# A change to a kernel

A Trainium2 kernel in Tile. Each change is traced through the code before it is run; then its result is given, and at the end why.

## The inputs

From the reference program:

~~~python
D_MODEL = 1024
BATCH = 1
SEQ = 512
DEPTH = 1
CHUNK = 64
Q_BLOCK = 128
EPS = 1e-6
D_MIX = D_MODEL
M_HEADS = 4
M_WIDTH = D_MIX // 2
M_HEAD_DIM = M_WIDTH // M_HEADS
CONV_WIDTH = 4
A_HEADS = 4
A_WIDTH = D_MIX - M_WIDTH
A_HEAD_DIM = A_WIDTH // A_HEADS
A_QK_DIM = A_HEAD_DIM // 2
IN_SIZES = (2 * M_WIDTH, M_WIDTH, M_WIDTH, M_HEADS, M_HEADS, A_WIDTH, A_WIDTH, A_WIDTH)
IN_COLS = sum(IN_SIZES)
IN_SPLITS = tuple(int(s) for s in np.cumsum(IN_SIZES)[:-1])
N_GROUPS = 4
EXPERTS_PER_GROUP = 8
N_EXPERTS = N_GROUPS * EXPERTS_PER_GROUP
TOP_K = 2
D_EXPERT = D_MODEL // 2
MOE_BLOCK = 256
PLE_DIM = 256
MIX_WIDTH = D_MODEL
POOL_WIDTH = MIX_WIDTH // 2
POOL_WINDOWS = (2, 4, 8, 16)
N_POOL_GROUPS = len(POOL_WINDOWS)
POOL_GROUP = POOL_WIDTH // N_POOL_GROUPS
HEAD_DIM = 64
ATTN_WIDTH = MIX_WIDTH - POOL_WIDTH
N_Q_HEADS = ATTN_WIDTH // HEAD_DIM
N_KV_HEADS = 2
GQA_GROUP = N_Q_HEADS // N_KV_HEADS
KV_WIDTH = N_KV_HEADS * HEAD_DIM
WINDOW = 128
BLOCK = 128
def setup_inputs(seed=0):
    out = dict(first_inputs(seed))
    for name, value in second_inputs(seed + 1).items():
        if name != "x":
            out[name + "_2"] = value
    return out
def setup_inputs(seed=0):
    import zlib
    import numpy as np
    out = dict(_drawn_inputs(seed))
    spreads = {}
    factors = {'norm1_w': 2.843,
     'b_igate': 64.0,
     'conv_b': 4.494,
     'm_norm_w': 3.349,
     'q_norm_w': 5.755,
     'k_norm_w': 4.75,
     'lambda_q1': 5.272,
     'a_norm_w': 3.881,
     'norm2_w': 3.847,
     'b_group': 6.177,
     'b_expert': 4.472,
     'attn_sinks_2': 200.0,
     'ln1_b_2': 2.889,
     'ln2_b_2': 3.154,
     'b_ple_gate_2': 8.0}
    for name, (base, spread) in spreads.items():
        noise = np.random.default_rng([zlib.crc32(name.encode()), seed]).standard_normal(out[name].shape)
        drawn = base * np.exp(spread * noise) if base else spread * noise
        out[name] = __import__('jax').numpy.asarray(drawn.astype(out[name].dtype))
    for name, factor in factors.items():
        out[name] = (out[name] * factor).astype(out[name].dtype)
    return out
~~~

## The kernel

This version passes the check below. Parts that the changes do not touch are left out, as marked.

~~~python
import math
from contextlib import ExitStack
import concourse.bass as bass
import concourse.tile as tile
from concourse import mybir
from concourse._compat import with_exitstack
F32 = mybir.dt.float32
F32R = mybir.dt.float32r
I32 = mybir.dt.int32
U32 = mybir.dt.uint32
AF = mybir.ActivationFunctionType
ALU = mybir.AluOpType
AX = mybir.AxisListType
PSUM = bass.MemoryType.PSUM
S, D = 512, 1024
NT = 4
EPS = 1e-6
BIG = 1e30
WB = 2112
LAMBDA_INIT = 0.8 - 0.6 * math.exp(0.0)
@with_exitstack
def hybrid_moe_block(ctx: ExitStack, tc: tile.TileContext, A, out):
    nc = tc.nc
    V, P, T, G = nc.vector, nc.scalar, nc.tensor, nc.gpsimd
    def bcast(ap, n, offset=0):
        return bass.AP(tensor=ap.tensor, offset=ap.offset + offset, ap=[[0, 128], [1, n]])
    const = ctx.enter_context(tc.tile_pool(name="const", bufs=1))
    small = ctx.enter_context(tc.tile_pool(name="small", bufs=4))
    big = ctx.enter_context(tc.tile_pool(name="big", bufs=3))
    psp = ctx.enter_context(tc.tile_pool(name="psp", bufs=2, space=PSUM))
    slots = ctx.enter_context(tc.tile_pool(name="slots", bufs=1, side="right"))
    NSLOT = 11
    RO = (10, 0, 1, 2, 4, 3, 5, 6, 7, 8, 9)
    def slot(i, dt=F32):
        return slots.tile([128, WB], dt, name=f"slot{i}", tag=f"s{i}")
    cur = {"raw": (0, 1), "hi": (2, 3), "lo": (4, 5), "n": 0}
    NPS = {"mm": 3, "sc": 2, "pt": 2, "po": 1}
    def bank(tag, shape=(128, 512)):
        return psp.tile(list(shape), F32, name=f"ps_{tag}", tag=tag, bufs=NPS[tag])
    def big_tile(shape, dt, name):
        return big.tile(shape, dt, name=name, tag="b16", bufs=3)
    def wload(parts, nk, n):
        raw = slot(cur["raw"][cur["n"] % 2])
        rv = raw[:, :nk * n].rearrange("p (k n) -> p k n", k=nk)
        o = 0
        for src, c, *ks in parts:
            if ks:
                nc.sync.dma_start(rv[:, ks[0]:ks[1]], src)
            else:
                nc.sync.dma_start(rv[:, :, o:o + c], src)
                o += c
        return rv
    def wsplit(rv, nk, n):
        hi = slot(cur["hi"][cur["n"] % 2], F32R)
        lo = slot(cur["lo"][cur["n"] % 2], F32R)
        cur["n"] += 1
        hv = hi[:, :nk * n].rearrange("p (k n) -> p k n", k=nk)
        lv = lo[:, :nk * n].rearrange("p (k n) -> p k n", k=nk)
        for h in range(2):
            s = slice(nk // 2 * h, nk // 2 * (h + 1))
            P.activation(hv[:, s], rv[:, s], AF.Copy)
            V.tensor_tensor(lv[:, s], rv[:, s], hv.bitcast(F32)[:, s], op=ALU.subtract)
        return hv, lv
    def wblock(parts, nk=8, n=256):
        return wsplit(wload(parts, nk, n), nk, n)
    def mm3(ps, lh, ll, rh, rl, first=True, last=True):
        seq = list(zip(lh, rh)) + list(zip(lh, rl)) + list(zip(ll, rh))
        for i, (a, b) in enumerate(seq):
            T.matmul(ps, a, b, start=first and i == 0, stop=last and i == len(seq) - 1)
    def rsqrt(dst, xh, n):
        t = small.tile([128, n], I32, name=f"rsi{n}")
        V.tensor_scalar(t, xh.bitcast(I32), 1, None, op0=ALU.logical_shift_right)
        y = small.tile([128, n], F32, name=f"rsy{n}")
        V.tensor_scalar(y.bitcast(I32), t, -1.0, 1593268703.0, op0=ALU.mult, op1=ALU.add)
        a = small.tile([128, n], F32, name=f"rsa{n}")
# ... lines 76 to 82 left out
    def run_all(*gens):
        gens = [iter(g) for g in gens]
        while gens:
            gens = [g for g in gens if next(g, StopIteration) is not StopIteration]
    x_in = A["x"].rearrange("o (t p) d -> p (o t) d", p=128)
    w_in = A["w_in"].rearrange("o (k p) n -> p (o k) n", p=128)
    es1 = ExitStack()
    pA = es1.enter_context(tc.tile_pool(name="pA", bufs=1))
    esx = ExitStack()
    px = esx.enter_context(tc.tile_pool(name="px", bufs=2))
    xts = []
    n1row = px.tile([128, D], F32, name="n1row", bufs=1)
    for t in range(NT):
        xt = px.tile([128, D], F32, name="xt", bufs=4)
        nc.sync.dma_start(xt, x_in[:, t])
        xts.append(xt)
        if t == 0:
            nc.scalar.dma_start(n1row, bcast(A["norm1_w"], D))
    def wi(c0, n):
        return [(w_in[:, :, c0:c0 + n], n)]
    C_MV, C_MO, C_G, C_AQ, C_AK, C_AV = 1024, 1536, 2048, 2056, 2568, 3080
    jp = const.tile([128, 128], I32)
    G.iota(jp, pattern=[[1, 128]], base=0, channel_multiplier=-1)
    ident = const.tile([128, 128], F32)
# ... lines 107 to 111 left out
    def half_ms(ss, n, eps):
        ms = small.tile([128, 1], F32, name="ms")
        V.tensor_scalar(ms, ss, 0.5 / n, 0.5 * eps, op0=ALU.mult, op1=ALU.add)
        return ms
    def turn(src, t, dh, dl, nch=8, c0=0):
        for j in range(0, nch, 4):
            pt = bank("pt", (128, 4, 128))
            for c in range(4):
                T.transpose(pt[:, c], src[:, (j + c) * 128:(j + c + 1) * 128], ident)
            ts = slice(t * 128, (t + 1) * 128)
            P.activation(dh[:, c0 + j:c0 + j + 4, ts], pt, AF.Copy)
            V.tensor_tensor(dl[:, c0 + j:c0 + j + 4, ts], pt, dh.bitcast(F32)[:, c0 + j:c0 + j + 4, ts], op=ALU.subtract)
    for t in range(NT):
        xn = px.tile([128, D], F32, name="xn")
        ss = small.tile([128, 1], F32, name="ss")
        P.activation(xn, xts[t], AF.Square, accum_out=ss)
        rs = small.tile([128, 1], F32, name="rs")
# ... lines 129 to 134 left out
    wk = es1.enter_context(tc.tile_pool(name="wk", bufs=2, reuse_waits="tile"))
    tri_incl = pA.tile([128, 128], F32)
    V.tensor_scalar(tri_incl, jp, 0.0, None, op0=ALU.is_ge)
    tri_strict = const.tile([128, 128], F32)
    V.tensor_scalar(tri_strict, jp, 0.0, None, op0=ALU.is_gt)
    ones = const.tile([128, 128], F32)
    V.memset(ones, 1.0)
    maskadd = pA.tile([128, 128], F32)
    V.tensor_scalar(maskadd, jp, 0.0, -BIG, op0=ALU.is_lt, op1=ALU.mult)
    NR = 56
    vrow = pA.tile([NR, 128], F32)
    VC = {}
# ... lines 147 to 157 left out
    cols = const.tile([128, NR], F32)
    def col(nm, i=0):
        c = VC[nm] + i
        return cols[:, c:c + 1]
    lam4 = pA.tile([128, 4, 64], F32)
    for i, nm in enumerate(("lambda_q1", "lambda_k1", "lambda_q2", "lambda_k2")):
        G.dma_start(lam4[:, i], bcast(A[nm], 64))
    gb = pA.tile([128, 8], F32)
    G.dma_start(gb[:, 0:4], bcast(A["b_igate"], 4))
    G.dma_start(gb[:, 4:8], bcast(A["b_fgate"], 4))
    mnw = pA.tile([128, 128], F32)
    G.dma_start(mnw, bcast(A["m_norm_w"], 128))
    anw = pA.tile([128, 128], F32)
# ... lines 171 to 174 left out
    neglam = const.tile([128, 1], F32)
    le = small.tile([128, 2], F32, name="le")
    lj = small.tile([128, 64], F32, name="lj")
# ... lines 178 to 180 left out
    lx = small.tile([128, 2], F32, name="lx")
    P.activation(lx, le, AF.Exp)
    V.scalar_tensor_tensor(neglam, lx[:, 1:2], LAMBDA_INIT, lx[:, 0:1], op0=ALU.subtract, op1=ALU.subtract)
    wqk = const.tile([128, 1], F32)
    V.scalar_tensor_tensor(wqk, col("q_norm_w"), 0.125, col("k_norm_w"), op0=ALU.mult, op1=ALU.mult)
    V.tensor_scalar(anw, anw, 1.0 - LAMBDA_INIT, None, op0=ALU.mult)
    def tok_proj(w, t, ncol, c0=0):
        hi, lo = w
        ps = bank("mm")
        ts = slice(t * 128, (t + 1) * 128)
        mm3(ps[:, :ncol], [hTh[:, k, ts] for k in range(8)], [hTl[:, k, ts] for k in range(8)],
            [hi[:, k, c0:c0 + ncol] for k in range(8)], [lo[:, k, c0:c0 + ncol] for k in range(8)])
        return ps
    def feat_proj(w, c0):
        hi, lo = w
        ps = bank("mm")
        mm3(ps, [hi[:, k, c0:c0 + 128] for k in range(8)], [lo[:, k, c0:c0 + 128] for k in range(8)],
            [hTh[:, k] for k in range(8)], [hTl[:, k] for k in range(8)])
        return ps
    mv1 = slot(10)[:, :NT * 4 * 129].rearrange("p (t h d) -> p t h d", t=NT, h=4)
    gpre = pA.tile([128, NT, 8], F32)
    V.memset(mv1[:, :, :, 128:129], 1.0)
# ... lines 203 to 205 left out
    def qk_slab(hd, i):
        if hd not in qks:
            qks[hd] = slot(6 + hd)
        return qks[hd][:, i * S:(i + 1) * S]
    def hm_slab(chunk, i):
        pr = (chunk // 2 + 2) % 4
        if pr not in hms:
            hms[pr] = slot(6 + pr, F32R)
        j = 2 * (chunk % 2) + i
        return hms[pr][:, j * S:(j + 1) * S]
    def qk_units(c0, b, is_k, blk=None):
        blk = blk or wblock(wi(c0 + 256 * b, 256))
        qn = []
        for t in range(NT):
            ps = tok_proj(blk, t, 256)
            sq = wk.tile([128, 256], F32, name="sq")
            P.activation(sq, ps[:, :256], AF.Square)
            q = wk.tile([128, 4, 64], F32, name="qn", bufs=5)
            P.activation(q, ps[:, :256].rearrange("p (g d) -> p g d", g=4), AF.Copy)
            ss = small.tile([128, 4], F32, name="qss")
            V.tensor_reduce(ss, sq.rearrange("p (g d) -> p g d", g=4), axis=AX.X, op=ALU.add)
            ms = small.tile([128, 4], F32, name="qms")
            V.tensor_scalar(ms, ss, 0.5 / 64, 0.5 * EPS, op0=ALU.mult, op1=ALU.add)
            rs = small.tile([128, 4], F32, name="qrs")
            rsqrt(rs, ms, 4)
            G.tensor_tensor(q, q, rs[:, :, None].to_broadcast([128, 4, 64]), op=ALU.mult)
            qn.append(q)
            yield
        for h in range(2):
            hd = 2 * b + h
# ... lines 236 to 246 left out
            else:
                aqT[hd] = qk_slab(hd, 0)
                P.activation(aqT[hd], ptf, AF.Copy)
        yield
    def copy_units(c0, b, dst):
        blk = wblock(wi(c0 + 256 * b, 256))
        for t in range(NT):
            ps = tok_proj(blk, t, 256)
            dst(t, b, ps[:, :256])
            yield
    def av_dst(t, b, ps):
        P.activation(av[:, t, 256 * b:256 * b + 256], ps, AF.Copy)
    def mv_dst(t, b, ps):
        P.activation(mv1[:, t, 2 * b:2 * b + 2, :128], ps.rearrange("p (h d) -> p h d", h=2), AF.Copy)
    def mo_units(b):
        n = 256 if b == 0 else 264
        blk = wblock(wi(C_MO + 256 * b, n), n=n)
        for t in range(NT):
            ps = tok_proj(blk, t, n)
            th = wk.tile([128, 256], F32, name="sq")
            P.activation(th, ps[:, :256], AF.Tanh, scale=0.5)
            if b:
                V.tensor_tensor(gpre[:, t], ps[:, 256:264], gb, op=ALU.add)
            V.tensor_scalar(tsg[:, t, 256 * b:256 * b + 256], th, 1.0, None, op0=ALU.add)
            yield
    def diff_units(h):
        po = bank("po", (128, NT, 128))
        r0s = small.tile([128, NT], F32, name="r0s")
        for t in range(NT):
            L = (t + 1) * 128
            ts = slice(t * 128, t * 128 + 128)
            nm = small.tile([128, 2], F32, name="nm")
            sm = small.tile([128, 2], F32, name="sm")
            p = []
            for c in range(2):
# ... lines 282 to 287 left out
                pc = wk.tile([128, S], F32, name=f"p{c}")
                P.activation(pc[:, :L], sc[:, :L], AF.Exp, bias=nm[:, c:c + 1], accum_out=sm[:, c:c + 1])
                p.append(pc)
            yield
            rr = small.tile([128, 2], F32, name="rr")
            V.reciprocal(rr, sm)
            V.tensor_copy(r0s[:, t:t + 1], rr[:, 0:1])
            cc = small.tile([128, 1], F32, name="cc")
# ... lines 296 to 300 left out
            aT = wk.tile([128, 4, 128], F32, name="aT")
# ... lines 302 to 304 left out
        o = wk.tile([128, NT, 128], F32, name="oh")
        V.tensor_tensor(o, po, r0s[:, :, None].to_broadcast([128, NT, 128]), op=ALU.mult)
        yield
        norm_turn(o, anw, EPS, 4 + h)
        yield
    def norm_turn(o, wrow, eps, chunk):
        sq = wk.tile([128, NT, 128], F32, name="nsq", bufs=1)
        P.activation(sq, o, AF.Square)
        ss = small.tile([128, NT], F32, name="qss")
        V.tensor_reduce(ss, sq, axis=AX.X, op=ALU.add)
        ms = small.tile([128, NT], F32, name="qms")
        V.tensor_scalar(ms, ss, 0.5 / 128, 0.5 * eps, op0=ALU.mult, op1=ALU.add)
        rs = small.tile([128, NT], F32, name="qrs")
# ... lines 318 to 327 left out
    gcol = pA.tile([128, NT, 4], F32)
    em = pA.tile([128, NT, 4], F32)
    mrow_d = tc.dram_tile([4, S], F32, name="mrow_d")
    def gates():
        gi = gpre[:, :, 0:4]
        gf = gpre[:, :, 4:8]
        gt = pA.tile([128, 6, NT, 4], F32, name="gt")
        P.activation(gt[:, 0], gf, AF.Abs)
        P.activation(gt[:, 1], gt[:, 0], AF.Exp, scale=-1.0)
        P.activation(gt[:, 2], gt[:, 1], AF.Ln, bias=1.0)
        V.tensor_scalar(gt[:, 3], gf, 0.0, None, op0=ALU.min)
        V.tensor_tensor(gt[:, 3], gt[:, 3], gt[:, 2], op=ALU.subtract)
        pF = bank("sc", (128, NT, 4))
# ... lines 341 to 348 left out
        grow = wk.tile([4, S], F32, name="p0")
        V.tensor_copy(grow, pg)
        Mrow = wk.tile([4, S], F32, name="p1")
# ... lines 352 to 359 left out
    def mlstm_proj_units(h):
        blk = wblock([(w_in[:, :, h * 128:(h + 1) * 128], 128), (w_in[:, :, 512 + h * 128:512 + (h + 1) * 128], 128)])
        for i in range(2):
            ps = feat_proj(blk, 128 * i)
            ch = 4 * i + h
            y = wk.tile([128, S], F32, name=f"mqk{i}", bufs=2)
# ... lines 366 to 370 left out
            th = wk.tile([128, S], F32, name="cth", bufs=1)
            P.activation(th, y, AF.Tanh, scale=0.5)
            V.scalar_tensor_tensor(y, th, 1.0, y, op0=ALU.add, op1=ALU.mult)
            mqk[h, i] = y
            yield
    def mlstm_units(h):
        q, k = mqk[h, 0], mqk[h, 1]
        MB = wk.tile([128, S], F32, name="MB", bufs=2)
        nc.sync.dma_start(MB, bass.AP(tensor=mrow_d.tensor, offset=mrow_d.offset + h * S, ap=[[0, 128], [1, S]]))
        V.tensor_scalar(MB, MB, -1.0, None, op0=ALU.mult)
        dm = wk.tile([128, 4, 128], F32, name="dm", bufs=1)
        V.tensor_tensor(dm, MB.rearrange("p (a b) -> p a b", a=4),
                        maskadd[:, None, :].to_broadcast([128, 4, 128]), op=ALU.add)
        PT = []
        for j in range(NT):
            n = S - 128 * j
            d = wk.tile([128, n], F32, name=f"D{j}", bufs=1)
# ... lines 388 to 392 left out
            V.scalar_tensor_tensor(d, ps[:, :n], 0.25 * 128.0 ** -0.5, d, op0=ALU.mult, op1=ALU.mult)
            PT.append(d)
            yield
        o = wk.tile([128, NT, 128], F32, name="oh")
        for t in range(NT):
# ... lines 398 to 400 left out
            da = small.tile([128, 1], F32, name="da")
            V.tensor_scalar(da, pn[:, 128:129], -1.0, em[:, t, h:h + 1], op0=ALU.mult, op1=ALU.max)
            V.tensor_scalar(da, pn[:, 128:129], da, None, op0=ALU.max)
            rd = small.tile([128, 1], F32, name="rd")
# ... lines 405 to 407 left out
            if t % 2:
                yield
        norm_turn(o, mnw, 4 * EPS, h)
        yield
    run_all(qk_units(C_AQ, 0, False, blk0))
    run_all(qk_units(C_AK, 0, True))
    run_all(copy_units(C_AV, 0, av_dst))
    run_all(diff_units(0), qk_units(C_AQ, 1, False))
    run_all(diff_units(1), qk_units(C_AK, 1, True))
    run_all(copy_units(C_AV, 1, av_dst))
    run_all(diff_units(2), mo_units(1))
    gates()
    run_all(diff_units(3), mo_units(0))
    run_all(copy_units(C_MV, 0, mv_dst))
    run_all(copy_units(C_MV, 1, mv_dst))
    run_all(mlstm_proj_units(0))
    run_all(mlstm_units(0), mlstm_proj_units(1))
    run_all(mlstm_units(1), mlstm_proj_units(2))
    w_out = A["w_out"].rearrange("o (k p) n -> p (o k) n", p=128)
    x1 = big_tile([128, NT, D], F32, "x1")
    def wo_tile(w, ws, ks, t, c0, n):
        ps = bank("mm")
        ts = slice(t * 128, (t + 1) * 128)
        mm3(ps[:, :n], [hmTh[k][:, ts] for k in ks], [hmTl[k][:, ts] for k in ks],
            [w[0][:, i, ws:ws + n] for i in range(len(ks))], [w[1][:, i, ws:ws + n] for i in range(len(ks))])
        xs = x1[:, t, c0:c0 + n]
        V.tensor_tensor(xs, ps[:, :n], xs, op=ALU.add)
    def woA_units():
        for b in range(4):
            w = wblock([(w_out[:, 4:8, 256 * b:256 * b + 256], 256, 0, 4), (w_out[:, 0:2, 256 * b:256 * b + 256], 256, 4, 6)],
                       nk=6, n=256)
            for t in range(NT):
                wo_tile(w, 0, (4, 5, 6, 7, 0, 1), t, 256 * b, 256)
                yield
    run_all(mlstm_units(2), mlstm_proj_units(3))
    nc.sync.dma_start(x1, x_in)
    run_all(mlstm_units(3), woA_units())
    woB = wblock([(w_out[:, 2:4], D)], nk=2, n=D)
    es1.close()
    wg_d = A["w_gate"].rearrange("o e (k p) n -> (o e) p k n", p=128)
    wu_d = A["w_up"].rearrange("o e (k p) n -> (o e) p k n", p=128)
    wd_d = A["w_down"].rearrange("o e (k p) n -> (o e) p k n", p=128)
    chunk_src = []
    for pr in range(16):
        for src in (wg_d, wu_d):
            for kh in range(2):
                for e in (2 * pr, 2 * pr + 1):
                    chunk_src.append(src[e, :, 4 * kh:4 * kh + 4, :])
        for nh in range(2):
            for e in (2 * pr, 2 * pr + 1):
                chunk_src.append(wd_d[e, :, :, 512 * nh:512 * nh + 512])
    chunks = []
    ring = []
    P_PLE = 9
    cap = [12 * P_PLE + NSLOT - 3]
    def next_slot(what, dt=F32):
        ring.append(what)
        return slot(RO[(len(ring) - 1) % NSLOT], dt)
    def load_chunks(at):
        while len(chunks) < min(cap[0], len(chunk_src)) and (len(ring) < NSLOT or ring[-NSLOT] < at):
            c = next_slot(len(chunks))[:, :2048].rearrange("p (k n) -> p k n", k=4)
            nc.sync.dma_start(c, chunk_src[len(chunks)])
            chunks.append(c)
    es_rt = ExitStack()
    prt = es_rt.enter_context(tc.tile_pool(name="prt", bufs=1, reuse_waits="tile"))
    es2 = ExitStack()
    pR = es2.enter_context(tc.tile_pool(name="pR", bufs=2, reuse_waits="tile"))
    wr = prt.tile([128, 8, 36], F32, name="wr")
    G.dma_start(wr[:, :, 0:4], A["w_group"].rearrange("o (k p) n -> p (o k) n", p=128))
    G.dma_start(wr[:, :, 4:36], A["w_expert"].rearrange("o (k p) n -> p (o k) n", p=128))
    rb = prt.tile([128, 36], F32, name="rb")
    G.dma_start(rb[:, 0:4], bcast(A["b_group"], 4))
    G.dma_start(rb[:, 4:36], bcast(A["b_expert"], 32))
    pin = prt.tile([128, NT, 256], F32, name="pin")
    G.dma_start(pin, A["p_2"].rearrange("a b (t p) c -> p (a b t) c", p=128))
    praw = prt.tile([128, 2, D], F32, name="praw")
    G.dma_start(praw, A["w_ple_2"].rearrange("o (k p) n -> p (o k) n", p=128))
    for k in range(8):
        V.tensor_scalar(wr[:, k], wr[:, k], col("norm2_w", k), None, op0=ALU.mult)
    ioti = pR.tile([128, 256], I32, name="ioti", bufs=1)
    G.iota(ioti, pattern=[[1, 256]], base=0, channel_multiplier=0)
    io256 = prt.tile([128, 256], F32, name="io256")
    G.tensor_copy(io256, ioti)
    iogi = pR.tile([128, 4, 8], I32, name="iogi", bufs=1)
    G.iota(iogi, pattern=[[1, 4], [0, 8]], base=0, channel_multiplier=0)
    iog = prt.tile([128, 32], F32, name="iog")
    G.tensor_copy(iog, iogi.rearrange("p a b -> p (a b)"))
    lg = prt.tile([128, NT, 40], F32, name="lg")
    G.memset(lg, -3.0e38)
    g8 = prt.tile([128, NT, 8], F32, name="g8")
    e8 = prt.tile([128, NT, 8], F32, name="e8")
    ef = prt.tile([128, NT, 2], F32, name="ef")
    oh = prt.tile([128, NT, 2, 32], F32, name="oh_e")
    tot = prt.tile([128, NT, 32], F32, name="tot")
    rk = prt.tile([128, NT, 2], F32, name="rk")
    slotn = prt.tile([128, NT, 2], F32, name="slotn")
    wt = prt.tile([128, NT, 2], F32, name="wt")
    h2h = big_tile([128, NT, D], F32R, "h2h")
    h2l = big_tile([128, NT, D], F32R, "h2l")
    def one_hot(oh_, sl, t, n):
        o = prt.tile([128, 256], F32, name="o1", bufs=2)
        V.tensor_scalar(o[:, :n], io256[:, :n], sl[:, t, 0:1], None, op0=ALU.is_equal)
        V.scalar_tensor_tensor(oh_[:, t, :n], io256[:, :n], sl[:, t, 1:2], o[:, :n], op0=ALU.is_equal, op1=ALU.add)
    def group_hot():
        return prt.tile([128, NT, 256], F32R, name="ohp", bufs=1)
    def route_tile(t):
        xr = x1[:, t]
        s2 = small.tile([128, 2], F32, name="s2")
        for j in range(2):
            sq = pR.tile([128, 512], F32, name="sq2")
            P.activation(sq, xr[:, 512 * j:512 * j + 512], AF.Square, accum_out=s2[:, j:j + 1])
        hT = pR.tile([128, 8, 128], F32, name="h2T")
# ... lines 520 to 524 left out
        ss = small.tile([128, 1], F32, name="ss")
        V.tensor_tensor(ss, s2[:, 0:1], s2[:, 1:2], op=ALU.add)
        rs = small.tile([128, 1], F32, name="rs")
# ... lines 528 to 534 left out
        gix = small.tile([128, 8], U32, name="gix")
        V.max_index(gix, g8[:, t], lg[:, t, 0:8])
        gf_ = small.tile([128, 1], F32, name="gixf")
        V.tensor_copy(gf_, gix[:, 0:1])
        el = small.tile([128, 32], F32, name="el")
# ... lines 540 to 542 left out
        eix = small.tile([128, 8], U32, name="eix")
# ... lines 544 to 551 left out
        oj = small.tile([128, 2, 32], F32, name="oj")
        V.tensor_tensor(oj, oh[:, t], pc[:, None, :].to_broadcast([128, 2, 32]), op=ALU.mult)
        V.tensor_reduce(rk[:, t], oj, axis=AX.X, op=ALU.add)
        far = small.tile([128, 2], F32, name="far")
        V.tensor_scalar(far, rk[:, t], 64.0, -65536.0, op0=ALU.is_ge, op1=ALU.mult)
        near = small.tile([128, 2], F32, name="near")
# ... lines 558 to 561 left out
        if t < NT - 1:
            h2 = pR.tile([128, D], F32, name="h2", bufs=1)
# ... lines 564 to 569 left out
    hot0 = group_hot()
    load_chunks(0)
    for t in range(NT):
        wo_tile(woB, 0, (2, 3), t, 0, 512)
        wo_tile(woB, 512, (2, 3), t, 512, 512)
        route_tile(t)
    es2.close()
    es3 = ExitStack()
    mp = es3.enter_context(tc.tile_pool(name="mp", bufs=2, reuse_waits="tile"))
    def evict_x(xT, j, ps, nb, n):
        if (j // nb) % 2:
            w = cols[:, VC["norm2_w"] + j:VC["norm2_w"] + j + nb, None]
            V.tensor_tensor(xT[:, j:j + nb, :n], ps, w.to_broadcast([128, nb, n]), op=ALU.mult)
        else:
            for c in range(nb):
                P.activation(xT[:, j + c, :n], ps[:, c], AF.Copy, scale=col("norm2_w", j + c))
    def dispatch(oh_, n, by_tile=False):
        xT = mp.tile([128, 8, 256], F32, name="xT", bufs=1)
        nb = 512 // n
        def part(ps, j, c, t):
            ds_ = slice((j + c) * 128, (j + c) * 128 + 128)
            for i, hh in enumerate((h2h, h2l)):
                T.matmul(ps[:, c], hh[:, t, ds_], oh_[:, t, :n],
                         start=i == 0 and t == 0 and (c == 0 or not by_tile), stop=i == 1 and t == NT - 1,
                         skip_group_check=by_tile)
        if by_tile:
            pss = [bank(b, (128, nb, n)) for b in ("mm", "mm", "mm", "po")]
            for t in range(NT):
                for j in range(4):
                    for c in range(nb):
                        part(pss[j], nb * j, c, t)
            for j in range(4):
                evict_x(xT, nb * j, pss[j], nb, n)
            return xT
        for j in range(0, 8, nb):
            ps = bank("pt", (128, nb, n))
            for c in range(nb):
                for t in range(NT):
                    part(ps, j, c, t)
            evict_x(xT, j, ps, nb, n)
        return xT
    def turn_hot(oh_, c0, n):
        pt = bank("pt", (128, NT, 128))
        for t in range(NT):
            T.transpose(pt[:n, t], oh_.bitcast(F32)[:, t, c0:c0 + n], ident)
        oT = mp.tile([128, NT, 128], F32R, name="oT", bufs=2)
        P.activation(oT[:n], pt[:n], AF.Copy)
        return oT
    def expert_rows(xT, c0, n, hot, wsrc):
        ne = n // 64
        gu = []
        for m in range(2):
            ps = bank("mm")
            for kh in range(2):
                for k in range(4):
                    for e in range(ne):
                        T.matmul(ps[64 * e:64 * e + 64], xT[:, 4 * kh + k, c0 + 64 * e:c0 + 64 * e + 64],
                                 wsrc(m, kh, e, k),
                                 start=kh == 0 and k == 0, stop=kh == 1 and k == 3, skip_group_check=True)
            gu.append(ps)
        oT, ws = hot()
        sl = mp.tile([128, 512], F32, name="sl", bufs=1)
        P.activation(sl[:n], gu[0][:n], AF.Silu)
        V.tensor_tensor(sl[:n], sl[:n], gu[1][:n], op=ALU.mult)
        pt = bank("pt", (128, 4, 128))
        for c in range(4):
            T.transpose(pt[:, c, :n], sl[:n, c * 128:(c + 1) * 128], ident[:n, :n])
        hT = mp.tile([128, 4, 128], F32, name="hT", bufs=1)
        P.activation(hT[:, :, :n], pt[:, :, :n], AF.Copy)
        for nh in range(2):
            ps = bank("mm")
            for k in range(4):
                for e in range(ne):
                    T.matmul(ps[64 * e:64 * e + 64], hT[:, k, 64 * e:64 * e + 64], wsrc(2, nh, e, k),
                             start=k == 0, stop=k == 3, skip_group_check=True)
            yh = mp.tile([128, 512], F32R, name="yh", bufs=2)
            yl = mp.tile([128, 512], F32R, name="yl", bufs=2)
            P.activation(yh[:n], ps[:n], AF.Copy, scale=ws[:n])
            V.scalar_tensor_tensor(yl[:n], ps[:n], ws[:n], yh.bitcast(F32)[:n], op0=ALU.mult, op1=ALU.subtract)
            for t in range(NT):
                pc = bank("sc")
                T.matmul(pc, oT[:n, t], yh[:n], start=True, stop=False)
                T.matmul(pc, oT[:n, t], yl[:n], start=False, stop=True)
                xs = x1[:, t, 512 * nh:512 * nh + 512]
                V.tensor_tensor(xs, pc, xs, op=ALU.add)
    xT = dispatch(hot0, 256, by_tile=True)
    gw = prt.tile([128, NT, 8], F32, name="gw")
    for t in range(NT):
        V.tensor_scalar(gw[:, t, 0:1], g8[:, t, 0:1], -1.0, None, op0=ALU.mult)
        P.activation(gw[:, t, 4:8], lg[:, t, 0:4], AF.Exp, bias=gw[:, t, 0:1], accum_out=gw[:, t, 1:2])
    V.tensor_tensor(gw[:, :, 2:3], e8[:, :, 1:2], e8[:, :, 0:1], op=ALU.subtract)
    P.activation(gw[:, :, 2:3], gw[:, :, 2:3], AF.Exp)
    V.scalar_tensor_tensor(gw[:, :, 3:4], gw[:, :, 2:3], 1.0, gw[:, :, 1:2], op0=ALU.add, op1=ALU.mult)
    V.reciprocal(wt[:, :, 0:1], gw[:, :, 3:4])
    V.tensor_tensor(wt[:, :, 1:2], wt[:, :, 0:1], gw[:, :, 2:3], op=ALU.mult)
    wd = prt.tile([128, NT, 2, 32], F32, name="wd")
    V.tensor_tensor(wd, oh, wt[:, :, :, None].to_broadcast([128, NT, 2, 32]), op=ALU.mult)
    V.tensor_tensor(wd[:, :, 0], wd[:, :, 0], wd[:, :, 1], op=ALU.add)
    wds = prt.tile([128, NT, 32, 2], F32R, name="wds")
    V.tensor_copy(wds[:, :, :, 0], wd[:, :, 0])
    V.tensor_tensor(wds[:, :, :, 1], wd[:, :, 0], wds.bitcast(F32)[:, :, :, 0], op=ALU.subtract)
    def slot_weights(oh_, c0, pr):
        pw = bank("po", (128, 4))
        for t in range(NT):
            T.matmul(pw, oh_[:, t, c0:c0 + 128], wds[:, t, 2 * pr:2 * pr + 2].rearrange("p e i -> p (e i)"),
                     start=t == 0, stop=t == NT - 1)
        ws = mp.tile([128, 1], F32, name="ws", bufs=3)
        for e in range(2):
            V.tensor_reduce(ws[64 * e:64 * e + 64], pw[64 * e:64 * e + 64, 2 * e:2 * e + 2], axis=AX.X, op=ALU.add)
        return ws
    def overflow():
        pcn = bank("po", (128, 32))
        for t in range(NT):
            T.matmul(pcn, ones, tot[:, t], start=t == 0, stop=t == NT - 1)
        novi = prt.tile([128, 32], I32, name="novi")
        V.tensor_scalar(novi, pcn, 1.0, -1.0, op0=ALU.max, op1=ALU.add)
        V.tensor_scalar(novi, novi, 6, None, op0=ALU.logical_shift_right)
        nov = prt.tile([128, 32], F32, name="nov")
        V.tensor_copy(nov, novi)
        oincl = prt.tile([128, 32], F32, name="oincl")
        V.tensor_tensor_scan(oincl, nov, nov, 0.0, op0=ALU.add, op1=ALU.bypass)
        obase = prt.tile([128, 32], F32, name="obase")
        V.tensor_tensor(obase, oincl, nov, op=ALU.subtract)
        novt = prt.tile([1, 1], I32, name="novt")
        V.tensor_copy(novt, oincl[0:1, 31:32])
        n_over = nc.values_load(novt[0:1, 0:1], min_val=0, max_val=15)
        with tc.If(n_over > 0):
            rki = prt.tile([128, NT, 2], I32, name="rki")
            V.tensor_copy(rki, rk)
            rqi = prt.tile([128, 2, NT, 2], I32, name="rqi")
            V.tensor_scalar(rqi[:, 0], rki, 6, None, op0=ALU.logical_shift_right)
            V.tensor_scalar(rqi[:, 1], rki, 63, None, op0=ALU.bitwise_and)
            rq = prt.tile([128, 2, NT, 2], F32, name="rq")
            V.tensor_copy(rq, rqi)
            osl = prt.tile([128, NT, 2], F32, name="osl")
            for t in range(NT):
                oj = small.tile([128, 2, 32], F32, name="oj")
                V.tensor_tensor(oj, oh[:, t], obase[:, None, :].to_broadcast([128, 2, 32]), op=ALU.mult)
                b0 = small.tile([128, 2], F32, name="ob0")
                V.tensor_reduce(b0, oj, axis=AX.X, op=ALU.add)
                q0 = small.tile([128, 2], F32, name="q0")
                V.tensor_scalar(q0, rq[:, 0, t], 0.0, 65536.0, op0=ALU.is_equal, op1=ALU.mult)
                V.tensor_tensor(b0, b0, rq[:, 0, t], op=ALU.add)
                V.tensor_scalar(b0, b0, -1.0, 64.0, op0=ALU.add, op1=ALU.mult)
                V.tensor_tensor(b0, b0, rq[:, 1, t], op=ALU.add)
                V.tensor_tensor(osl[:, t], b0, q0, op=ALU.subtract)
            ce = prt.tile([1, 16, 32], F32, name="oce")
            V.tensor_tensor(ce, io256[0:1, :16, None].to_broadcast([1, 16, 32]),
                            oincl[0:1, None, :].to_broadcast([1, 16, 32]), op=ALU.is_ge)
            oe = prt.tile([1, 16], F32, name="oe")
            V.tensor_reduce(oe, ce, axis=AX.X, op=ALU.add)
            oei = prt.tile([1, 16], I32, name="oei")
            V.tensor_scalar(oei, oe, 31.0, None, op0=ALU.min)
            oetab = tc.dram_tile([16, 1], I32, name="oetab")
            with nc.allow_non_contiguous_dma(reason="a small table"):
                nc.sync.dma_start(oetab.rearrange("b o -> o b"), oei)
            with tc.For_i(0, n_over, 1) as i:
                ei = prt.tile([1, 1], I32, name="lei")
                nc.sync.dma_start(ei, oetab[bass.ds(i, 1)])
                ev = nc.sync.value_load(ei[0:1, 0:1], min_val=0, max_val=31)
                oh_ = group_hot()
                pw = bank("po", (128, 2))
                for t in range(NT):
                    one_hot(oh_, osl, t, 64)
                    for c in range(2):
                        o = prt.tile([128, 256], F32, name="o1", bufs=2)
                        V.tensor_scalar(o[:, :64], io256[:, :64], osl[:, t, c:c + 1], None, op0=ALU.is_equal)
                        T.matmul(pw[:64, 0:1], o[:, :64], wt[:, t, c:c + 1], start=t == 0 and c == 0,
                                 stop=t == NT - 1 and c == 1)
                ws = mp.tile([128, 1], F32, name="ws", bufs=3)
                V.tensor_copy(ws[:64], pw[:64, 0:1])
                xT = dispatch(oh_, 64)
                oT = turn_hot(oh_, 0, 64)
                def wsrc(m, half, e, k):
                    w = mp.tile([128, 512], F32, name="lw", bufs=2)
                    src = (wg_d, wu_d, wd_d)[m][bass.ds(ev, 1)].rearrange("e p k n -> p (e k) n")
                    nc.sync.dma_start(w, src[:, 4 * half + k] if m < 2 else src[:, k, 512 * half:512 * half + 512])
                    return w
                expert_rows(xT, 0, 64, lambda: (oT, ws), wsrc)
                V.tensor_scalar(osl, osl, -64.0, None, op0=ALU.add)
    ple = tc.dram_tile([S, D], F32, name="ple")
    def ple_rows():
        cap[0] = len(chunk_src)
        wv = [next_slot(-1, F32R)[:, :2 * D].rearrange("p (k n) -> p k n", k=2) for _ in range(2)]
        P.activation(wv[0], praw, AF.Copy)
        V.tensor_tensor(wv[1], praw, wv[0].bitcast(F32), op=ALU.subtract)
        pT = next_slot(-1, F32R)[:, :4 * S].rearrange("p (i k s) -> p i k s", i=2, k=2)
        for k in range(2):
            pt = bank("pt", (128, 4, 128))
            for t in range(NT):
                T.transpose(pt[:, t], pin[:, t, k * 128:(k + 1) * 128], ident)
            ptf = pt.rearrange("p a b -> p (a b)")
            P.activation(pT[:, 0, k], ptf, AF.Copy)
            V.tensor_tensor(pT[:, 1, k], ptf, pT.bitcast(F32)[:, 0, k], op=ALU.subtract)
        for t in range(NT):
            ts = slice(t * 128, (t + 1) * 128)
            for h in range(2):
                ps = bank("mm")
                hs = slice(512 * h, 512 * h + 512)
                mm3(ps, [pT[:, 0, k, ts] for k in range(2)], [pT[:, 1, k, ts] for k in range(2)],
                    [wv[0][:, k, hs] for k in range(2)], [wv[1][:, k, hs] for k in range(2)])
                pst = mp.tile([128, 512], F32, name="pst", bufs=1)
                P.activation(pst, ps, AF.Copy, scale=0.5)
                nc.scalar.dma_start(ple[ts, hs], pst)
    for g in range(8):
        if g:
            oh_ = group_hot()
            sl = small.tile([128, NT, 2], F32, name="slp")
            V.tensor_scalar(sl, slotn, -256.0 * g, None, op0=ALU.add)
            for t in range(NT):
                one_hot(oh_, sl, t, 256)
            xT = dispatch(oh_, 256)
        else:
            oh_ = hot0
        for i in range(2):
            pr = 2 * g + i
            if pr == P_PLE:
                ple_rows()
            def wsrc(m, half, e, k):
                c = 12 * pr + 4 * m + 2 * half
                if e == 0 and k == 0:
                    load_chunks(c)
                return chunks[c + e][:, k]
            def hot():
                return turn_hot(oh_, 128 * i, 128), slot_weights(oh_, 128 * i, pr)
            expert_rows(xT, 128 * i, 128, hot, wsrc)
        if g == 0:
            overflow()
    es3.close()
    es_rt.close()
    FR = [RO[(len(ring) + i) % NSLOT] for i in range(NSLOT)]
    cur.update(raw=(FR[0], FR[1]), hi=(FR[2], FR[3]), lo=(FR[4], FR[5]), n=0)
    w_in2 = A["w_in_2"].rearrange("o (k p) n -> p (o k) n", p=128)
    def wi2(*spans):
        return wblock([(w_in2[:, :, a:b], b - a) for a, b in spans])
    kv = wi2((1024, 1280))
    h_h = big_tile([128, 8, S], F32R, "h_h")
    h_l = big_tile([128, 8, S], F32R, "h_l")
    def tok3(w, t, ncol, c0=0):
        hi, lo = w
        ps = bank("mm")
        ts = slice(t * 128, (t + 1) * 128)
        mm3(ps[:, :ncol], [h_h[:, k, ts] for k in range(8)], [h_l[:, k, ts] for k in range(8)],
            [hi[:, k, c0:c0 + ncol] for k in range(8)], [lo[:, k, c0:c0 + ncol] for k in range(8)])
        return ps
    def feat3(w, c0, ps=None, a=0, b=S):
        hi, lo = w
        ps = ps or bank("mm")
        mm3(ps[:, a:b], [hi[:, k, c0:c0 + 128] for k in range(8)], [lo[:, k, c0:c0 + 128] for k in range(8)],
            [h_h[:, k, a:b] for k in range(8)], [h_l[:, k, a:b] for k in range(8)])
        return ps
    def quad(i):
        return slot(i, F32R)[:, :4 * S].rearrange("p (c s) -> p c s", c=4)
    yTh = quad(FR[7]), quad(FR[8])
    yTl = quad(FR[9]), quad(FR[10])
    es6 = ExitStack()
    pa = es6.enter_context(tc.tile_pool(name="pa", bufs=2, reuse_waits="tile"))
    scr = pa.tile([128, NT, 2, 256], F32, name="sc")
    ndi = scr.bitcast(I32)[:, 0, 0]
    G.iota(ndi, pattern=[[1, 256]], base=-128, channel_multiplier=-1)
    nd, ob, ob2 = scr[:, 1, 0], scr[:, 2, 0], scr[:, 3, 0]
    V.tensor_copy(nd, ndi)
    V.tensor_scalar(ob, nd, 0.0, -BIG, op0=ALU.is_gt, op1=ALU.mult)
    V.tensor_scalar(ob2, nd, -128.0, -BIG, op0=ALU.is_le, op1=ALU.mult)
    V.tensor_tensor(ob, ob, ob2, op=ALU.add)
    bias = slot(FR[6])[:, :2048].rearrange("p (c g j) -> p c g j", c=4, g=2)
    for c in range(4):
        for g in range(2):
            V.scalar_tensor_tensor(bias[:, c, g], nd, 2.0 ** -(4 * g + c + 1), ob, op0=ALU.mult, op1=ALU.add)
    sink = pa.tile([128, 2, 4], F32, name="sink", bufs=1)
    nc.scalar.dma_start(sink.rearrange("p a b -> p (a b)"), bcast(A["attn_sinks_2"], 8))
    wp = pa.tile([128, 4, 128], F32, name="wp", bufs=1)
    nc.scalar.dma_start(wp, A["w_pool_2"].rearrange("o g c d -> c (o g) d"))
    cnt = pa.tile([128, 16], I32, name="cnt", bufs=1)
    G.iota(cnt, pattern=[[1, 16]], base=1, channel_multiplier=0)
    cfix = pa.tile([128, 5, 16], F32, name="cfix", bufs=1)
# ... lines 846 to 849 left out
    kT = [pa.tile([128, S], F32, name=f"kT{g}", bufs=1) for g in range(2)]
    vv = pa.tile([128, NT, 128], F32, name="vv", bufs=1)
    ya = pa.tile([128, NT, 512], F32, name="ya", bufs=1)
    pads = [pa.tile([128, 16 + S], F32, name=f"pad{i}", bufs=1) for i in range(3)]
# ... lines 854 to 857 left out
    def swa_units(c, qT):
        sc = pa.tile([128, NT, 2, 256], F32, name="sc")
        mx = small.tile([128, NT, 2], F32, name="wmx")
        for n in range(NT):
# ... lines 862 to 869 left out
            if n % 2:
                yield
        sk = sink[:, None, :, c].to_broadcast([128, NT, 2])
        V.tensor_tensor(mx, mx, sk, op=ALU.max)
        nm = small.tile([128, NT, 2], F32, name="wnm")
        V.tensor_scalar(nm, mx, -1.0, None, op0=ALU.mult)
        es_ = small.tile([128, NT, 2], F32, name="wes")
        V.tensor_tensor(es_, nm, sk, op=ALU.add)
        P.activation(es_, es_, AF.Exp)
        sm = small.tile([128, NT, 2], F32, name="wsm")
        po = bank("po", (128, NT, 2, 64))
        for n in range(NT):
# ... lines 882 to 884 left out
            eT = pa.tile([128, 2, 2, 128], F32, name="eT")
# ... lines 886 to 898 left out
            if n % 2:
                yield
        V.tensor_tensor(sm, sm, es_, op=ALU.add)
        rr = small.tile([128, NT, 2], F32, name="wrr")
        V.reciprocal(rr, sm)
        for n in range(NT):
            V.tensor_tensor(ya[:, n].rearrange("p (g c d) -> p g c d", g=2, c=4)[:, :, c], po[:, n],
                            rr[:, n, :, None].to_broadcast([128, 2, 64]), op=ALU.mult)
        yield
    def pool_group(g, ps):
        w = 2 ** (g + 1)
# ... lines 910 to 917 left out
        dT = pa.tile([128, S], F32, name="dT", bufs=1)
# ... lines 919 to 925 left out
    def q_units(b):
        q0 = 512 + 128 * b
        w = wi2(*[(q0 + 256 * g + 64 * c, q0 + 256 * g + 64 * c + 64) for c in range(2) for g in range(2)])
        for c in range(2):
            ps = feat3(w, 128 * c)
            qT = pa.tile([128, S], F32, name="qT")
            P.activation(qT, ps, AF.Copy)
            qTs[2 * b + c] = qT
            yield
    def u_units(b):
        w = wi2((256 * b, 256 * b + 256))
        for c in range(2):
            ps = feat3(w, 128 * c)
            pool_group(2 * b + c, ps)
            yield
    for t in range(NT):
        turn(x1[:, t], t, h_h, h_l)
# ... lines 943 to 949 left out
    ALPHA = 2.0 ** 0.25
    def wo2_block(r0, nh):
        return wblock([(w_out2[:, r0:r0 + 4, 512 * nh:512 * nh + 512], 512)], nk=4, n=512)
    def wo2_tile(w, ks, t, nh):
        ps = bank("mm")
        ts = slice(t * 128, (t + 1) * 128)
        mm3(ps, [yTh[k // 4][:, k % 4, ts] for k in ks], [yTl[k // 4][:, k % 4, ts] for k in ks],
            [w[0][:, i] for i in range(4)], [w[1][:, i] for i in range(4)])
        xs = x1[:, t, 512 * nh:512 * nh + 512]
        if ks[0] == 0:
            V.scalar_tensor_tensor(xs, xs, ALPHA, ps, op0=ALU.mult, op1=ALU.add)
        else:
            V.tensor_tensor(xs, ps, xs, op=ALU.add)
    def wo2A_units():
        for nh in range(2):
            w = wo2_block(0, nh)
            for t in range(NT):
                wo2_tile(w, (0, 1, 2, 3), t, nh)
                yield
    run_all(swa_units(0, qTs[0]), u_units(1))
    run_all(swa_units(1, qTs[1]), q_units(1))
# ... lines 971 to 976 left out
    pv = es7.enter_context(tc.tile_pool(name="pv", bufs=2, reuse_waits="tile"))
    def row(nm):
        t = pv.tile([128, D], F32, name="row")
        nc.scalar.dma_start(t, bcast(A[nm], D))
        return t
    bst = [const.tile([128, 2, 6], F32, name=f"bst{t}") for t in range(NT)]
    def ln_stats(t, h):
        V.bn_stats(bst[t][:, h], x1[:, t, 512 * h:512 * h + 512])
    def layer_norm(t, gr, br):
        mv = small.tile([128, 2], F32, name="bmv")
        V.bn_aggr(mv, bst[t])
        ve = small.tile([128, 1], F32, name="ms")
        V.tensor_scalar(ve, mv[:, 1:2], 0.5, 0.5e-5, op0=ALU.mult, op1=ALU.add)
        rs = small.tile([128, 1], F32, name="rs")
        rsqrt(rs, ve, 1)
        V.scalar_tensor_tensor(x1[:, t], x1[:, t], mv[:, 0:1], gr, op0=ALU.subtract, op1=ALU.mult)
        V.scalar_tensor_tensor(x1[:, t], x1[:, t], rs, br, op0=ALU.mult, op1=ALU.add)
# ... lines 994 to 1005 left out
    pf = es7.enter_context(tc.tile_pool(name="pf", bufs=2, reuse_waits="tile"))
    pv = pf
    for hf in range(2):
        qs = [pf.tile([128, 4, S], F32R, name=f"fq{i}", bufs=1) for i in range(3)] + [quad(FR[6 + i]) for i in range(5)]
        fh = [qs[2 * (i // 4)][:, i % 4] for i in range(16)]
        fl = [qs[2 * (i // 4) + 1][:, i % 4] for i in range(16)]
        def ff1_out(i, ps):
            r = pf.tile([128, S], F32, name="fr")
            P.activation(r, ps, AF.Relu)
            V.tensor_tensor(r, ps, r, op=ALU.mult)
            P.activation(fh[i], r, AF.Copy)
            V.tensor_tensor(fl[i], r, fh[i].bitcast(F32), op=ALU.subtract)
        for b in range(8):
            c0 = 2048 * hf + 256 * b
            w = wblock([(w_ff1[:, :, c0:c0 + 256], 256)])
            if hf == 0 and b == 0:
                ps2 = [bank("mm"), bank("mm")]
                for a in (0, 256):
# ... lines 1024 to 1032 left out
        for nb in range(4):
            cs = slice(256 * nb, 256 * nb + 256)
            last = hf == 1 and nb == 3
            pss = [bank("mm"), bank("mm"), bank("sc"), bank("sc")]
            ws = {}
            def ff2(t, kg):
                hi, lo = ws[kg]
                ts = slice(t * 128, (t + 1) * 128)
                mm3(pss[t][:, :256], [fh[8 * kg + k][:, ts] for k in range(8)], [fl[8 * kg + k][:, ts] for k in range(8)],
                    [hi[:, k, :256] for k in range(8)], [lo[:, k, :256] for k in range(8)],
                    first=kg == 0, last=kg == 1)
            def done(t):
                xs = x1[:, t, cs]
                if hf == 0:
                    V.scalar_tensor_tensor(xs, xs, ALPHA, pss[t][:, :256], op0=ALU.mult, op1=ALU.add)
                else:
                    V.tensor_tensor(xs, xs, pss[t][:, :256], op=ALU.add)
                    if nb % 2:
                        ln_stats(t, nb // 2)
# ... lines 1052 to 1066 left out
    pv = es8.enter_context(tc.tile_pool(name="pz", bufs=2, reuse_waits="tile"))
    bg = row("b_ple_gate_2")
    pl = [pv.tile([128, D], F32, name=f"pl{t}", bufs=1) for t in range(NT)]
# ... lines 1070 to 1073 left out
    for b in range(4):
        cs = slice(256 * b, 256 * b + 256)
        w = wblock([(w_pg[:, :, cs], 256)])
        for t in range(NT):
            ps = tok3(w, t, 256)
            z = pv.tile([128, 256], F32, name="z", bufs=4)
# ... lines 1080 to 1085 left out
_INS = ["x", "norm1_w", "w_in", "b_igate", "b_fgate", "conv_w", "conv_b", "m_norm_w", "q_norm_w", "k_norm_w",
# ... lines 1087 to 1090 left out
def kernel(**inputs):
# ... lines 1092 to 1096 left out
    for name in _INS:
        a = _np.ascontiguousarray(inputs[name])
        arrays[f"in_{name}_dram"] = a
        aps[name] = nc.dram_tensor(f"in_{name}_dram", a.shape, mybir.dt.from_np(a.dtype), kind="ExternalInput").ap()
    out = nc.dram_tensor("out_0_dram", (1, S, D), F32, kind="ExternalOutput").ap()
    with tile.TileContext(nc) as tc:
        hybrid_moe_block(tc, aps, out)
    r = _run(nc, [arrays], core_ids=[0])
    return r.results[0]["out_0_dram"]
~~~

## The check

Each version is built for the chip and then run in the instruction-level simulator with its race detector on. The run must end, and the outputs must be finite and agree with the reference within bounds. A version can fail by a data race, a semaphore race, a deadlock, NaN or inf, wrong values, a read of memory that it has not written, or a refusal by the build. The simulator fills memory that was never written with NaN and refuses most reads of bytes that still belong to an earlier tile. Tile gives a tile its slot at its first write; tiles of one tag take their slots in the order in which the code first writes them, while other ready work may be reordered; a deadlock over slots is found when the kernel is built. The race detector takes semaphore waits and drains, with what follows from them, as order. Queue order serves between TensorE's matmuls and transposes, except in the row-tile case below; on another engine it does not order a compute instruction's write after an earlier compute instruction's read, whatever the distance. It also counts as data races, when nothing orders them, two engines on one PSUM bank and 32-partition quadrant, reads included; two matmuls from different row tiles of one tiling mode into one bank and quadrant; and two Pool instructions in which different Q7 cores both read or both write the same 16 partitions, the cores being counted from each operand's start partition. A wait on an engine's compute instruction covers its earlier compute instructions. Most reads of SBUF or PSUM bytes last written under another tensor's name are refused, padding included.

## Change 1, to the kernel above

~~~diff
--- before.py
+++ after.py
@@ -458,7 +458,7 @@
                 chunk_src.append(wd_d[e, :, :, 512 * nh:512 * nh + 512])
     chunks = []
     ring = []
-    P_PLE = 9
+    P_PLE = 11
     cap = [12 * P_PLE + NSLOT - 3]
     def next_slot(what, dt=F32):
         ring.append(what)
@@ -615,6 +615,7 @@
         oT = mp.tile([128, NT, 128], F32R, name="oT", bufs=2)
         P.activation(oT[:n], pt[:n], AF.Copy)
         return oT
+    fill = [iter(())]
     def expert_rows(xT, c0, n, hot, wsrc):
         ne = n // 64
         gu = []
@@ -627,6 +628,7 @@
                                  wsrc(m, kh, e, k),
                                  start=kh == 0 and k == 0, stop=kh == 1 and k == 3, skip_group_check=True)
             gu.append(ps)
+            next(fill[0], None)
         oT, ws = hot()
         sl = mp.tile([128, 512], F32, name="sl", bufs=1)
         P.activation(sl[:n], gu[0][:n], AF.Silu)
@@ -652,6 +654,7 @@
                 T.matmul(pc, oT[:n, t], yl[:n], start=False, stop=True)
                 xs = x1[:, t, 512 * nh:512 * nh + 512]
                 V.tensor_tensor(xs, pc, xs, op=ALU.add)
+            next(fill[0], None)
     xT = dispatch(hot0, 256, by_tile=True)
     gw = prt.tile([128, NT, 8], F32, name="gw")
     for t in range(NT):
@@ -761,6 +764,7 @@
             ptf = pt.rearrange("p a b -> p (a b)")
             P.activation(pT[:, 0, k], ptf, AF.Copy)
             V.tensor_tensor(pT[:, 1, k], ptf, pT.bitcast(F32)[:, 0, k], op=ALU.subtract)
+        yield
         for t in range(NT):
             ts = slice(t * 128, (t + 1) * 128)
             for h in range(2):
@@ -771,6 +775,7 @@
                 pst = mp.tile([128, 512], F32, name="pst", bufs=1)
                 P.activation(pst, ps, AF.Copy, scale=0.5)
                 nc.scalar.dma_start(ple[ts, hs], pst)
+                yield
     for g in range(8):
         if g:
             oh_ = group_hot()
@@ -784,7 +789,7 @@
         for i in range(2):
             pr = 2 * g + i
             if pr == P_PLE:
-                ple_rows()
+                fill[0] = ple_rows()
             def wsrc(m, half, e, k):
                 c = 12 * pr + 4 * m + 2 * half
                 if e == 0 and k == 0:
~~~

### Trace

1. Hunks in order.
 - `P_PLE = 11`: `cap[0]` becomes 12*11+11-3 = 140 instead of 116.
 - `fill = [iter(())]`: a Python cell holding an empty iterator.
 - `next(fill[0], None)` after each `m` of `expert_rows`, and after each `nh`: four calls per `expert_rows`.
 - Two `yield`s in `ple_rows`: one after `wv` and `pT` are built, one after each of the 8 (t, h) bodies (tag "mm", `pst`, the `ple` store).
 - `fill[0] = ple_rows()`: at pr 11 the generator is created but not started.

2. Do earlier calls meet trouble? For pr 0 to 10, and in `overflow()`, `fill[0]` is the empty iterator, so `next` returns None and emits nothing. The `For_i` body is untouched.

3. Ring before pr 11. `load_chunks(at)` takes chunk n while `ring[-NSLOT] < at`. The last call of pr 10 has c = 120+8+2 = 130. Chunk n reuses position n-11, so n up to 140 is allowed, and the cap stops it at 140 chunks, 0..139. At pr 11, m = 0, `load_chunks(132)` and `load_chunks(134)` add nothing. Chunks 132..135 are present.

4. Is the start of the generator safe? The first `next` comes after m = 0. It sets `cap[0]` to 192 and takes ring positions 140, 141 and 142 for `wv[0]`, `wv[1]` and `pT`. These reuse the slots of positions 129, 130 and 131, chunks last read in pr 10. The old arithmetic carries over exactly, so this point closes.

5. Progress of the generator.
 - pr 11: the preparation after m = 0, t0h0 after m = 1, t0h1 after nh = 0, t1h0 after nh = 1.
 - pr 12: t1h1 after m = 0, t2h0 after m = 1, t2h1 after nh = 0, t3h0 after nh = 1.
 - pr 13: t3h1 after m = 0.

 Every body reads both `wv` and all of `pT`'s k planes, so `wv[0]` is last read in pr 13.

6. Does `load_chunks` respect that? The entries for these three slots are -1, and -1 is below every `at`. From chunk 140 on, chunk n sits at position n+3 and reuses position n-8. In pr 11, m = 1: `load_chunks(136)` takes 140..143 and `load_chunks(138)` takes 144 and 145. At nh = 0, `load_chunks(140)` takes 146 and 147. It then meets positions 140..142, all -1, and takes 148, 149 and 150. It stops at chunk 151, whose predecessor is chunk 140. Position 151 mod 11 is 8, as is 140 mod 11, so chunk 148 asks for tag s7 (`RO[8]` is 7), the slot of `wv[0]`, with `bufs=1`.

7. When can chunk 148 be written? The `nc.sync.dma_start` into it is its first write and takes the slot only after `wv[0]` is released, which depends on all accessors of `wv[0]`, t3h1 included. Could the scheduler simply hold that DMA and run the later `ple` matmuls first? Other ready work may be reordered, so this alone is no cycle; the consumers decide.

8. Who reads chunk 148? In pr 12, m = 0 has c = 144 and 146, reading chunks 144..147, which reuse slots of chunks 136..139 and are obtainable. For m = 1, kh = 0: c = 144+4 = 148. The first matmul into that `ps = bank("mm")`, with e = 0 and k = 0, reads `chunks[148]`. So that "mm" tile's first write waits on the chunk-148 DMA.

9. Can t2h0 pass it? Its `ps = bank("mm")` is first written later in code than the "mm" tile of pr 12, m = 1. Tiles of one tag are first written in code order, so three "mm" buffers do not help: t2h0, t2h1, t3h0 and t3h1 stay behind the m = 1 tile.
 The cycle is: m = 1 of pr 12 needs chunk 148; chunk 148 needs slot s7; s7 needs `wv[0]` released; that needs t2h0 through t3h1; t2h0 needs the m = 1 "mm" tile written first. No schedule breaks it. Chunk 149 with `wv[1]` repeats it, and chunk 150 with `pT` does so through kh = 1.

10. Remaining places. `pst` has one buffer, written by ScalarE and drained by its own DMA; nothing in that pair waits on a later chunk. The `ple` matmuls fall between completed `expert_rows` groups, each in its own "mm" bank; the Trainium skill limits `first_mm` clearing to the bank and quadrants written, so no open accumulation is disturbed. The left-out lines of `overflow` and `route_tile` do not bear on the ring.

11. Weighing: the -1 markers say "free at once", true only while `ple_rows` ran to its end before the next load. Spread over three pairs, its operands outlive the loads that reclaim their slots, and the "mm" order closes the loop. The fault is certain and is met at build time, before any value or race could be seen. The forecast is a slot deadlock.

Verdict before the run: it deadlocks (chance of passing: 4 in 100).

### Result

The version deadlocked.

~~~text
DeadlockException: Deadlock detected!
Tile ohp_7082 (needed by I-7087, InstTensorScalarPtr from kernel.py::510) is waiting for a slot of tag 'ohp' (without tag= or offset=, a tile's tag is its name) of pool 'prt' (bufs=1); all of that tag's slots are held by ohp_6660.
Tile o1_7091 (needed by I-7092, InstTensorScalarPtr from kernel.py::509) is waiting for a slot of tag 'o1' (without tag= or offset=, a tile's tag is its name) of pool 'prt' (bufs=2); all of that tag's slots are held by o1_7085, o1_7088.
Tile slot7_6573 (needed by I-6574, InstDMACopy from kernel.py::469) is waiting for a slot of tag 's7' of pool 'slots' (bufs=1); all of that tag's slots are held by slot7_6485.
Tile slot8_6575 (needed by I-6576, InstDMACopy from kernel.py::469) is waiting for a slot of tag 's8' of pool 'slots' (bufs=1); all of that tag's slots are held by slot8_6486.
Tile slot9_6577 (needed by I-6578, InstDMACopy from kernel.py::469) is waiting for a slot of tag 's9' of pool 'slots' (bufs=1); all of that tag's slots are held by slot9_6489.
Tile slot10_6848 (needed by I-6849, InstDMACopy from kernel.py::469) is waiting for a slot of tag 's10' of pool 'slots' (bufs=1); all of that tag's slots are held by slot10_6618.
Tile slot0_6889 (needed by I-6890, InstDMACopy from kernel.py::469) is waiting for a slot of tag 's0' of pool 'slots' (bufs=1); all of that tag's slots are held by slot0_6620.
Tile slot1_6891 (needed by I-6892, InstDMACopy from kernel.py::469) is waiting for a slot of tag 's1' of pool 'slots' (bufs=1); all of that tag's slots are held by slot1_6751.
Tile slot2_6932 (needed by I-6933, InstDMACopy from kernel.py::469) is waiting for a slot of tag 's2' of pool 'slots' (bufs=1); all of that tag's slots are held by slot2_6753.
Tile slot4_6934 (needed by I-6935, InstDMACopy from kernel.py::469) is waiting for a slot of tag 's4' of pool 'slots' (bufs=1); all of that tag's slots are held by slot4_6763.
[cut]
~~~

## Trying a fix

Steps 6 to 9 found it: `slot7_6573`, `slot8_6575` and `slot9_6577` match chunks 148 to 150, waiting for `wv[0]`, `wv[1]` and `pT`, held by 6485, 6486 and 6489. The list is cut. The ring must pass over those positions while `ple_rows` is unfinished.

~~~diff
--- before.py
+++ after.py
@@ -461,4 +461,5 @@
     P_PLE = 11
     cap = [12 * P_PLE + NSLOT - 3]
+    held = [False]
     def next_slot(what, dt=F32):
         ring.append(what)
@@ -466,4 +467,7 @@
     def load_chunks(at):
         while len(chunks) < min(cap[0], len(chunk_src)) and (len(ring) < NSLOT or ring[-NSLOT] < at):
+            if held[0] and ring[-NSLOT] == -1:
+                ring.append(-1)
+                continue
             c = next_slot(len(chunks))[:, :2048].rearrange("p (k n) -> p k n", k=4)
             nc.sync.dma_start(c, chunk_src[len(chunks)])
@@ -754,4 +758,5 @@
     def ple_rows():
         cap[0] = len(chunk_src)
+        held[0] = True
         wv = [next_slot(-1, F32R)[:, :2 * D].rearrange("p (k n) -> p k n", k=2) for _ in range(2)]
         P.activation(wv[0], praw, AF.Copy)
@@ -777,4 +782,5 @@
                 nc.scalar.dma_start(ple[ts, hs], pst)
                 yield
+        held[0] = False
     for g in range(8):
         if g:
~~~

Eight slots still rotate, so chunk n replaces chunk n-8 and each call still supplies its two chunks. The tenth `next`, in pair 13, clears `held[0]` before `load_chunks(164)`; no later load precedes an operand's last use. Nine skipped positions change `FR`, but it stays a permutation of equal slots. PSUM has one "mm" buffer left while both `gu` banks live. Left-out lines naming fixed slots are the small remaining risk. Chance of passing: 90 in 100.

The patched version passed the check.

The run confirms the cause and the forecast, for the check only, since the patched version was not run on a chip. The patch cures the fault and keeps all of the change's `yield`s. It gives up prefetch: chunks run at most eight ahead while three slots are lent. `load_chunks(156)` passes over the three positions for the last time, before t3h1, so the slots rejoin the ring only at `load_chunks(164)`. That `held[0]` falls one `next` after t3h1 costs nothing, since `load_chunks(160)` and `load_chunks(162)` meet no -1. No other printed place needs mending.

## Why change 1 failed

The rule that decides the case is the check's statement that tiles of one tag are first written in code order: it keeps t2h0's "mm" tile behind pair 12's m = 1 tile, whose first matmul reads chunk 148. In the first kernel `ple_rows()` ran to its end before the next load, which protected the -1 marks.

On a chip. The build stops while the instructions are being ordered, so no program exists and nothing reaches a chip.

The trace in hindsight. The forecast was right. Steps 6 to 9 decided it, and the message bears out the tags s7, s8 and s9. Step 9's last sentence is inexact: the first write of pair 12's m = 1 tile reads only chunk 148, so chunks 149 and 150 close a cycle through the nh = 0 "mm" tile, which needs m = 1 complete and stands before t2h1. Step 10's remark on left-out lines of `route_tile` rests on lines not printed, and it is false of `overflow`, which is printed whole. The "mm" edge is not in the visible part of the message. The patched version keeps the same `pst`, the same `yield`s and the same places of the bodies, so its pass supports step 10's closing of those places.

To carry over. When a helper that borrows slots from a ring becomes a generator spread over later work, check that the ring does not mark its slots as free at once. Find the first loads that reclaim them, and whether any tile whose first write waits for such a load stands, within its tag, before one of the helper's remaining tiles.
